# A change to a kernel

A Trainium2 kernel in raw Bass. Each change is traced through the code before it is run; then its result is given, and at the end why.

## The inputs

From the reference program:

~~~python
D_MODEL = 1024
BATCH = 1
SEQ = 256
DEPTH = 2
CHUNK = 64
Q_BLOCK = 128
LN_EPS = 1e-5
DEEPNORM_ALPHA = (2 * DEPTH) ** 0.25
DEEPNORM_BETA = (8 * DEPTH) ** -0.25
D_FF = 2816
FFN_RES = 0.5
H_A = 8
HD_A = 64
ROT_A = HD_A // 4
ROPE_THETA = 500000.0
A_W = H_A * 2 * HD_A
H_B = 16
P_B = 64
D_INNER = H_B * P_B
G_B = 2
N_B = 128
CONV_B = 4
CONV_DIM = D_INNER + 2 * G_B * N_B
H_C = 16
HD_C = 64
C_W = H_C * HD_C
N_BRANCH = 3
BR_W = 1024
_SEGMENTS = (A_W, A_W, A_W, D_INNER, CONV_DIM, H_B, C_W, C_W, C_W, N_BRANCH * D_MODEL)
SPLIT_POINTS = tuple(int(v) for v in np.cumsum(_SEGMENTS)[:-1])
N_IN = int(sum(_SEGMENTS))
DEPTH_2 = 1
D_MIX = D_MODEL
HEAD_DIM = 64
GDN_HEADS = (D_MIX // 2) // HEAD_DIM
GDN_WIDTH = GDN_HEADS * HEAD_DIM
CONV_K = 4
SWA_Q_HEADS = (D_MIX // 2) // HEAD_DIM
SWA_KV_HEADS = 2
SWA_GROUP = SWA_Q_HEADS // SWA_KV_HEADS
SWA_Q_WIDTH = SWA_Q_HEADS * HEAD_DIM
SWA_KV_WIDTH = SWA_KV_HEADS * HEAD_DIM
WINDOW = 128
BLOCK = 128
N_GROUPS = 4
def setup_inputs(seed=0):
    out = dict(first_inputs(seed))
    for name, value in second_inputs(seed + 1).items():
        if name != "x":
            out[name + "_2"] = value
    return out
def setup_inputs(seed=0):
    import zlib
    import numpy as np
    out = dict(_drawn_inputs(seed))
    spreads = {}
    factors = {'gate_bias': 8.0,
     'diff_lambda': 3.077,
     'diff_subln_g': 8.0,
     'ssm_conv_b': 7.289,
     'ssm_D': 8.0,
     'ssm_norm_g': 8.0,
     'b_ada_2': 4.749,
     'gdn_out_norm_2': 3.968,
     'q_norm_2': 8.0,
     'k_norm_2': 8.0,
     'sinks_2': 64.0,
     'b_group_2': 24.557,
     'b_router_2': 27.769}
    for name, (base, spread) in spreads.items():
        noise = np.random.default_rng([zlib.crc32(name.encode()), seed]).standard_normal(out[name].shape)
        drawn = base * np.exp(spread * noise) if base else spread * noise
        out[name] = jnp.asarray(drawn.astype(out[name].dtype))
    for name, factor in factors.items():
        out[name] = (out[name] * factor).astype(out[name].dtype)
    return out
~~~

## The kernel

This version passes the check below. Parts that the changes do not touch are left out, as marked.

~~~python
from contextlib import ExitStack
import numpy as np
import concourse.bass as bass
from concourse import mybir
F32 = mybir.dt.float32
F32R = mybir.dt.float32r
I32 = mybir.dt.int32
ACT = mybir.ActivationFunctionType
ALU = mybir.AluOpType
AX = mybir.AxisListType
P = 128
TT = 2
TOK = P * TT
# ... lines 14 to 24 left out
HA, HDA, ROT_A = 8, 64, 16
# ... lines 26 to 28 left out
HC, HDC = 16, 64
# ... lines 30 to 37 left out
W2 = dict(qkv=0, z=3 * G2W, ab=4 * G2W, sq=4 * G2W + 2 * H2, skv=5 * G2W + 2 * H2)
# ... lines 39 to 42 left out
R_XBC, R_GATES, R_QKC, R_MT, R_BRT, ROOM = 2048, 5192, 6984, 7240, 13128, 17224
R_SPARE = ROOM - D
CONSTS = {}
def shape_constants():
    p = np.arange(P)[:, None]
    j = np.arange(P)[None, :]
    parts = [
        ("ident", p == j),
# ... lines 51 to 73 left out
    at, cols = 0, []
# ... lines 75 to 81 left out
def build(nc, A, out, stop=99):
# ... lines 83 to 102 left out
    room = sb("room", [P, ROOM])
    ps = ctx.enter_context(nc.psum_tensor("ps", [P, 8, 512], F32))
    def const(name, rows=P):
        at, n = CONSTS[name]
        return consts[0:rows, at:at + n]
    ident = const("ident")
    def view(t, at, *dims):
        n = int(np.prod(dims))
        names = " ".join(f"d{i}" for i in range(len(dims)))
        return t[:, at:at + n].rearrange(f"p ({names}) -> p {names}", **{f"d{i}": d for i, d in enumerate(dims)})
# ... lines 113 to 115 left out
    brT = [over(f"brT_{part}", [P, KT, TOK], "room", R_BRT + 2048 * i) for i, part in enumerate(("hi", "lo"))]
# ... lines 117 to 123 left out
    def view_bank(b, *dims):
        names = " ".join(f"d{i}" for i in range(len(dims)))
        n = int(np.prod(dims))
        return ps[:, b, 0:n].rearrange(f"p ({names}) -> p {names}", **{f"d{i}": d for i, d in enumerate(dims)})
# ... lines 128 to 187 left out
    class ToFeatures:
# ... lines 189 to 194 left out
        def pe(self, pe, kp, bank):
            for kk in range(2):
                for t in range(TT):
                    k, at = 2 * kp + kk, kk * TOK + t * P
                    ins = pe.transpose(ps[:, bank, at:at + P], self.src[:, t, k * P:(k + 1) * P], ident)
            ins.then_inc(feat_turned, 1)
        def act(self, act, kp, bank):
            act.wait_ge(feat_turned, self.value(kp))
            nc.scalar.copy(self.dst[0][:, 2 * kp:2 * kp + 2, :], view_bank(bank, 2, TOK)).then_inc(feat_rounded, 1)
        def dve(self, dve, kp, bank):
            dve.wait_ge(feat_rounded, self.value(kp))
            k = slice(2 * kp, 2 * kp + 2)
            nc.vector.tensor_tensor(self.dst[1][:, k, :], view_bank(bank, 2, TOK), self.dst[0][:, k, :], ALU.subtract).then_inc(feat_split, 1)
# ... lines 208 to 225 left out
    class Dense:
# ... lines 227 to 251 left out
        def pe(self, pe, c, half, tiles=(0, 1)):
# ... lines 253 to 279 left out
        def source(self, part):
            b = self.banks[part]
            return ps[:, b:b + 1, 0:self.n] if self.kind == "tok" else view_bank(b, 2, TOK)
# ... lines 283 to 291 left out
    class Gated:
# ... lines 293 to 313 left out
        def down_pieces(self, u, c):
            def pieces(slot, i):
                rows = self.down_rows(u if i is None else i * 2 + u, c)
                return (raw[slot][:, 0:512], rows[:, 0:512]), (raw[slot][:, 512:], rows[:, 512:])
# ... lines 318 to 353 left out
        def pe(self, pe):
# ... lines 355 to 366 left out
            def turn_hidden(u, i):
                for t in range(TT):
                    pe.wait_ge(hid_done, self.halves(u, t, i))
                    for k in range(2):
                        ins = pe.transpose(ps[:, 6 + t, k * P:(k + 1) * P], hid[:, t, k * P:(k + 1) * P], ident)
                    ins.then_inc(hid_turned, 1)
            def down_half(ch, c, t, first):
                w = [v[:] for v in (hi[ch.hi_slot], lo[ch.slot])]
                for half in range(2):
                    cols = slice(half * 512, (half + 1) * 512)
# ... lines 377 to 477 left out
    class ModulationPieces:
# ... lines 479 to 481 left out
        rows = room[0:72, R_SPARE:R_SPARE + P]
# ... lines 483 to 485 left out
        def load_columns(self, act):
            at = 0
            for name, n in (("c_2", KT), ("b_ada_2", 6 * KT), ("norm_mix_2", KT), ("norm_ffn_2", KT)):
                act.dma_start(self.rows[at:at + n], A[name].rearrange("z (k p) -> (z k) p", p=P)).then_inc(self.rows_par, 16)
                at += n
        def turn_pe(self, pe):
            pe.wait_ge(self.rows_par, 64)
            pe.transpose(ps[:, 7, 0:72], self.rows, ident[0:72, 0:72]).then_inc(self.turned, 1)
# ... lines 494 to 498 left out
    class Gap:
# ... lines 500 to 505 left out
        def rows(self, k):
            return room[:, k * ADA_COLS:(k + 1) * ADA_COLS]
        def sp(self, sp, k):
# ... lines 509 to 511 left out
            sp.dma_start(self.rows(k), w[:, k, at:at + ADA_COLS]).then_inc(pieces.full[k % 2], 16)
        def pool(self, pool):
            for k in range(KT):
                pool.wait_ge(pieces.full[k % 2], (self.first * 4 + k // 2 + 1) * 16)
                if k == 0:
                    pool.wait_ge(pieces.turned, 2)
                    await_at_least(pool, pieces.summed, self.first)
                    nc.gpsimd.tensor_scalar(pieces.acc, self.rows(k), cols2[:, k:k + 1], None, ALU.mult).then_inc(pieces.multiplied, 1)
                else:
                    nc.gpsimd.tensor_scalar(self.rows(k), self.rows(k), cols2[:, k:k + 1], None, ALU.mult)
                    pool.drain()
                    nc.gpsimd.tensor_tensor(pieces.acc, pieces.acc, self.rows(k), ALU.add).then_inc(pieces.multiplied, 1)
# ... lines 524 to 534 left out
    class Norm:
        def __init__(self, l, nth, source, r, g, b, before, gap, turned=True):
# ... lines 537 to 548 left out
        def dve(self, dve):
# ... lines 550 to 567 left out
            dve.wait_ge(ln_squared, n)
            V.tensor_scalar(small[:, 30:31], small[:, 29:30], 1.0 / D, LN_EPS, ALU.mult, ALU.add)
            V.tensor_scalar(small[:, 31:32], mv[:, 1:2], LN_EPS, None, ALU.add).then_inc(pow_asked, 1)
            V.scalar_tensor_tensor(out=y[:, 1, :], in0=x[:, 1, :], scalar=mv[:, 0:1], in1=ln_par[:, 0, :], op0=ALU.subtract, op1=ALU.mult)
            dve.drain()
            dve.wait_ge(pow_done, self.power)
            for q in range(4):
                c = slice(q * D // 4, (q + 1) * D // 4)
                for t in range(TT):
                    ins = V.scalar_tensor_tensor(out=x[:, t, c], in0=y[:, t, c], scalar=small[:, 32 + t:33 + t], in1=ln_par[:, 1, c],
                                                 op0=ALU.mult, op1=ALU.add)
                ins.then_inc(ln_done, 1)
            if self.toT is not None:
                for kp in range(4):
                    self.toT.dve(dve, kp, kp)
            if self.gap is not None:
                self.gap.dve(dve)
        def pool(self, pool):
            pool.wait_ge(pow_asked, self.power)
            nc.gpsimd.tensor_tensor(small[:, 32:34], small[:, 30:32], const("minus_half")[:, 0:2], ALU.pow).then_inc(pow_done, 1)
        def pe(self, pe):
            if self.gap is not None:
                self.gap.pe(pe)
            if self.toT is not None:
                for kp in range(4):
                    pe.wait_ge(ln_done, self.number * 4 + kp + 1)
                    self.toT.pe(pe, kp, kp)
        def act(self, act):
            n, spare = self.number + 1, room[:, R_SPARE:R_SPARE + D]
            act.wait_ge(ln_added, n)
            nc.scalar.activation(spare, x[:, 0, :], ACT.Identity, scale=-1.0 / D, accum_out=small[:, 28:29]).then_inc(ln_mean, 1)
            act.drain()
            nc.scalar.activation(spare, x[:, 0, :], ACT.Square, bias=small[:, 28:29], accum_out=small[:, 29:30]).then_inc(ln_squared, 1)
            if self.toT is not None:
                for kp in range(4):
                    self.toT.act(act, kp, kp)
    w_mix = lambda l: layer_of(A["w_mix_in"], l)
    half_added, gate_par = sem("branch_added"), sem("gate_par")
    class Merge:
        def __init__(self, l, nth, r):
            self.l, self.nth, self.r = l, nth, r
            self.wb = A["w_branch"][l:l + 1, r].rearrange("z k n -> (z k) n")
            self.gates = merged if nth == 0 else view(room, R_GATES, TT, D)
            self.gate, self.branch = [], []
        def plan_gate(self, half):
            def bias(pe, half=half):
                pe.wait_ge(gate_par, (self.l * 3 + self.nth + 1) * 16)
                for t in range(TT):
                    pe.matmul(ps[:, self.gate[half].banks[t], :], const("ones", 1), gate_row[:, half * 512:(half + 1) * 512], start=True, stop=False)
            self.gate.append(Dense("tok", w_mix(self.l), C_G + self.r * D + half * 512, 512, xT, bias=bias, evacs=(2, 0)))
            return self.gate[-1]
        def plan_branch(self, half, gate):
            self.branch.append(Dense("tok", self.wb, half * 512, 512, brT, gate=gate, evacs=(0, 2)))
            return self.branch[-1]
        def load(self, pool):
            pool.dma_start(gate_row[:], A["gate_bias"][self.l:self.l + 1, self.r, :]).then_inc(gate_par, 16)
        def added(self, half):
            return self.l * 4 + (self.nth - 1) * 2 + half + 1
        def act(self, act, half):
            cols = slice(half * 512, (half + 1) * 512)
            b = self.gate[half]
            act.wait_ge(used, b.done)
            if self.nth == 2:
                act.wait_ge(half_added, self.added(half) - 2)
            for t in range(TT):
                nc.scalar.activation(self.gates[:, t, cols], ps[:, b.banks[t], :], ACT.Sigmoid).then_inc(evac_act, 1)
        def dve(self, dve, half):
            cols = slice(half * 512, (half + 1) * 512)
            b = self.branch[half]
            dve.wait_ge(used, b.done)
            dve.wait_ge(evac_act, self.gate[half].evac_act)
            for t in range(TT):
                nc.vector.tensor_tensor(self.gates[:, t, cols], self.gates[:, t, cols], ps[:, b.banks[t], :], ALU.mult).then_inc(evac_dve, 1)
            if self.nth:
                dve.drain()
                nc.vector.tensor_tensor(merged[:, :, cols], merged[:, :, cols], self.gates[:, :, cols], ALU.add).then_inc(half_added, 1)
    class DiffAttention:
        par, lam_sum, lam_exp = sem("a_par"), sem("a_lam_sum"), sem("a_lam_exp")
        roped, q_turned, k_turned, qT_done, kT_done = (sem(f"a_{n}") for n in ("roped", "q_turned", "k_turned", "qT", "kT"))
        scored, masked, exped, mixed = sem("a_scored"), sem("a_masked"), sem("a_exped"), sem("a_mixed")
# ... lines 648 to 654 stand in the diff
        sq = view(room, R_BRT + 3680, TT, P)
        pr = view(room, R_BRT + 3936, 2, HDA)
        w = [scratch[:, 384 * e:384 * (e + 1)] for e in range(2)]
        wT = [view(scratch, 768 + 384 * e, 3, P) for e in range(2)]
        s0, s1 = ([sm[:, a:b].rearrange("p (m k) -> p m k", m=2) for sm in (room[:, R_BRT + 2048 + 768 * e:R_BRT + 2816 + 768 * e] for e in range(2))]
                  for a, b in ((0, 256), (256, 768)))
        squares = st[:, 0:16]
        subln = vecs[:, 0:2 * HDA]
        lam4 = view(vecs, 128, 4, HDA)
        def __init__(self, l):
            self.l = l
            plan.powers += 1
            self.power = plan.powers
        def nth(self, h):
            return self.l * HA + h + 1
        def load(self, pool):
            pool.dma_start(self.subln, A["diff_subln_g"][self.l:self.l + 1, :].partition_broadcast(P)).then_inc(self.par, 16)
            pool.dma_start(vecs[:, 128:384], A["diff_lambda"].rearrange("l a d -> l (a d)")[self.l:self.l + 1, :].partition_broadcast(P)).then_inc(self.par, 16)
        def pool(self, pool):
            pool.wait_ge(pow_asked, self.power)
            nc.gpsimd.tensor_tensor(self.st[:, 32:48], self.st[:, 16:32], const("minus_half")[:, 0:16], ALU.pow).then_inc(pow_done, 1)
        def turn_heads(self, pe, h):
            if h == 0:
                pe.wait_ge(self.roped, self.l + 1)
# ... lines 679 to 688 stand in the diff
            pe.wait_ge(self.qT_done, self.nth(h))
            pe.wait_ge(self.kT_done, self.nth(h))
            await_at_least(pe, self.masked, self.nth(h - 1))
# ... lines 692 to 698 stand in the diff
            pe.wait_ge(self.mixed, self.nth(h))
            for b in range(3):
                ins = pe.transpose(ps[:, self.BANK_Q, b * P:(b + 1) * P], self.w[h % 2][:, b * P:(b + 1) * P], ident)
            ins.then_inc(self.w_turned, 1)
        def outputs(self, pe, h):
            pe.wait_ge(self.wT_done, self.nth(h))
            out, wT, v = view_bank(self.BANK_K, 2, P), self.wT[h % 2], self.qkv[:, 2, :, h * P:(h + 1) * P]
            pe.matmul(out[:, 0, :], wT[:, 0, :], v[:, 0, :], start=True, stop=True)
            pe.matmul(out[:, 1, :], wT[:, 1, :], v[:, 0, :], start=True, stop=False)
            pe.matmul(out[:, 1, :], wT[:, 2, :], v[:, 1, :], start=False, stop=True).then_inc(self.out_done, 1)
        def act_lambda(self, act):
            act.wait_ge(self.lam_sum, self.l + 1)
# ... lines 711 to 717 stand in the diff
            at = 0
            for t in range(TT):
                keys = (t + 1) * P
                for m in range(2):
                    c = 2 * t + m
                    ins = nc.scalar.activation(self.sm[e][:, at:at + keys], self.sm[e][:, at:at + keys], ACT.Exp,
                                               bias=self.hs[e][:, c:c + 1], accum_out=self.hs[e][:, 4 + c:5 + c])
                    at += keys
            ins.then_inc(self.exped, 1)
        def act_wT(self, act, h):
            act.wait_ge(self.w_turned, self.nth(h))
            nc.scalar.copy(self.wT[h % 2], view_bank(self.BANK_Q, 3, P)).then_inc(self.wT_done, 1)
        def act_out(self, act, h):
            act.wait_ge(self.out_done, self.nth(h))
            out = view_bank(self.BANK_K, TT, P)
            nc.scalar.copy(br[:, :, h * P:(h + 1) * P], out)
            for t in range(TT):
                ins = nc.scalar.activation(self.sq[:, t, :], out[:, t, :], ACT.Square, accum_out=self.squares[:, 2 * h + t:2 * h + t + 1])
            ins.then_inc(self.squared, 1)
        def dve_rope(self, dve):
            V, half = nc.vector, ROT_A // 2
            for t in range(TT):
                maps = self.qkv[:, 0:2, t, :].rearrange("p j (m d) -> p j m d", d=HDA)
                a, b = maps[:, :, :, 0:half], maps[:, :, :, half:ROT_A]
                cos, sin = (bc(const(c)[:, t * half:(t + 1) * half].unsqueeze(1).unsqueeze(1), [P, 2, 16, half]) for c in ("cos_a", "sin_a"))
                ac, bs, bcs, as_ = (view(room, R_BRT + 256 * (4 * t + i), 2, 16, half) for i in range(4))
                V.tensor_tensor(ac, a, cos, ALU.mult)
                V.tensor_tensor(bs, b, sin, ALU.mult)
                V.tensor_tensor(bcs, b, cos, ALU.mult)
                V.tensor_tensor(as_, a, sin, ALU.mult)
                dve.drain()
                V.tensor_tensor(a, ac, bs, ALU.subtract)
                V.tensor_tensor(b, bcs, as_, ALU.add)
            dve.drain()
            dve.sem_inc(self.roped, 1)
        def dve_lambda(self, dve):
            V, st, l = nc.vector, self.st, self.l
            dve.wait_ge(self.par, l * 32 + 32)
            V.tensor_tensor(self.pr, self.lam4[:, 0:4:2, :], self.lam4[:, 1:4:2, :], ALU.mult)
            dve.drain()
            V.tensor_reduce(st[:, 50:52], self.pr, AX.X, ALU.add).then_inc(self.lam_sum, 1)
            V.tensor_copy(st[:, 56:57], const("lam_init")[:, l:l + 1])
            V.tensor_copy(st[:, 57:58], const("one_minus_lam")[:, l:l + 1])
            dve.drain()
            V.tensor_scalar(self.subln, self.subln, st[:, 57:58], None, ALU.mult)
            dve.wait_ge(self.lam_exp, l + 1)
            V.tensor_tensor(st[:, 54:55], st[:, 53:54], st[:, 52:53], ALU.subtract)
            dve.drain()
            V.tensor_tensor(st[:, 55:56], st[:, 54:55], st[:, 56:57], ALU.subtract)
# ... lines 767 to 777 stand in the diff
            dve.drain()
            V.tensor_reduce(self.hs[e][:, 0:2], self.s0[e], AX.X, ALU.max, negate=True)
            V.tensor_reduce(self.hs[e][:, 2:4], self.s1[e], AX.X, ALU.max, negate=True).then_inc(self.masked, 1)
        def dve_mix(self, dve, h):
            V, e, st = nc.vector, h % 2, self.st
            hs, w = self.hs[e], self.w[e]
            dve.wait_ge(self.exped, self.nth(h))
            V.reciprocal(hs[:, 8:12], hs[:, 4:8])
            dve.drain()
            V.tensor_scalar(hs[:, 12:16], hs[:, 8:12], st[:, 55:56], None, ALU.mult)
            V.tensor_scalar(w[:, 0:P], self.s0[e][:, 0, :], hs[:, 8:9], None, ALU.mult)
            V.tensor_scalar(w[:, P:3 * P], self.s1[e][:, 0, :], hs[:, 10:11], None, ALU.mult)
            dve.drain()
            V.scalar_tensor_tensor(out=w[:, 0:P], in0=self.s0[e][:, 1, :], scalar=hs[:, 13:14], in1=w[:, 0:P], op0=ALU.mult, op1=ALU.add)
            V.scalar_tensor_tensor(out=w[:, P:3 * P], in0=self.s1[e][:, 1, :], scalar=hs[:, 15:16], in1=w[:, P:3 * P],
                                   op0=ALU.mult, op1=ALU.add).then_inc(self.mixed, 1)
        def dve_moments(self, dve):
            dve.wait_ge(self.squared, self.nth(HA - 1))
            nc.vector.tensor_scalar(self.st[:, 16:32], self.squares, 1.0 / P, LN_EPS, ALU.mult, ALU.add).then_inc(pow_asked, 1)
        def dve_scale(self, dve):
            dve.wait_ge(pow_done, self.power)
            for h in range(HA):
                for t in range(TT):
                    head = br[:, t, h * P:(h + 1) * P]
                    ins = nc.vector.scalar_tensor_tensor(out=head, in0=head, scalar=self.st[:, 32 + 2 * h + t:33 + 2 * h + t], in1=self.subln,
                                                         op0=ALU.mult, op1=ALU.mult)
            ins.then_inc(self.ready, 1)
    class StickBreaking:
        scored, absed, logged, stay, summed, shifted, weighed, out_done, copied = (
            sem(f"c_{n}") for n in ("scored", "abs", "log", "stay", "summed", "shifted", "weighed", "out", "copied"))
        PAIRS = HC // 2
        qk = view(room, R_QKC, 16, TOK)
        v = view(room, R_QKC + 4096, TT, D)
        z, lg = ([view(t, at + 768 * j, 2, 384) for t, at in ((scratch, 0), (room, R_GATES))] for j in range(2))
        def __init__(self, l):
            self.l = l
        def nth(self, j):
            return self.l * self.PAIRS + j + 1
        def scores(self, pe, j):
            g = j % 2
            if j > 1:
                pe.wait_ge(self.copied, self.nth(j - 2))
            q, k = self.qk[:, j, :], self.qk[:, 8 + j, :]
            for e in range(2):
                rows, bank = slice(e * HDC, (e + 1) * HDC), ps[:, 2 * g + e, :]
                pe.matmul(bank[:, 0:TOK], k[rows, 0:P], q[rows], start=True, stop=True)
                ins = pe.matmul(bank[:, TOK:384], k[rows, P:TOK], q[rows, P:TOK], start=True, stop=True)
            ins.then_inc(self.scored, 1)
        def sums(self, pe, j):
            g = j % 2
            pe.wait_ge(self.stay, self.nth(j))
            for e in range(2):
                bank = ps[:, 2 * g + e, :]
                pe.matmul(bank[:, 0:384], const("from_"), self.lg[g][:, e, :], start=True, stop=False)
                ins = pe.matmul(bank[:, P:TOK], const("ones"), self.lg[g][:, e, TOK:384], start=False, stop=True)
            ins.then_inc(self.summed, 1)
        def out(self, g):
            return ps[:, 2 * g:2 * g + 2, 384:512]
        def outputs(self, pe, j):
            g = j % 2
            pe.wait_ge(self.weighed, self.nth(j))
            out = self.out(g)
            for e in range(2):
                cols = slice(e * HDC, (e + 1) * HDC)
                a, v = self.z[g][:, e, :], self.v[:, :, j * P + e * HDC:j * P + (e + 1) * HDC]
                pe.matmul(out[:, 0, cols], a[:, 0:P], v[:, 0, :], start=True, stop=True)
                pe.matmul(out[:, 1, cols], a[:, P:TOK], v[:, 0, :], start=True, stop=False)
                ins = pe.matmul(out[:, 1, cols], a[:, TOK:384], v[:, 1, :], start=False, stop=True)
            ins.then_inc(self.out_done, 1)
        def act_log(self, act, j):
            g = j % 2
            act.wait_ge(self.absed, self.nth(j))
            nc.scalar.activation(self.lg[g], self.lg[g], ACT.Exp, scale=-1.0)
            act.drain()
            nc.scalar.activation(self.lg[g], self.lg[g], ACT.Ln, bias=1.0).then_inc(self.logged, 1)
        def act_weights(self, act, j):
            g = j % 2
            act.wait_ge(self.shifted, self.nth(j))
            nc.scalar.activation(self.z[g], self.z[g], ACT.Exp).then_inc(self.weighed, 1)
        def act_out(self, act, j):
# ... lines 858 to 877 left out
    class Convolve:
# ... lines 879 to 903 left out
        def act_silu(self, act, g):
            act.wait_ge(self.added, self.n + g + 1)
            cs = slice(self.group(g)[0], self.group(g)[-1] + 1)
# ... lines 907 to 910 left out
    class Scan:
# ... lines 912 to 931 left out
        sums = view(small, 208, TT, GB, 2)
# ... lines 933 to 954 left out
        def turn_taps(self, pe, bank):
            pe.wait_ge(self.par, (self.l + 1) * 80)
            pe.transpose(ps[:, bank, 0:self.N_PAR], self.raw, ident[0:self.N_PAR, 0:self.N_PAR]).then_inc(self.cw_turned, 1)
# ... lines 958 to 962 left out
        def turn_x(self, pe, t):
            for c in range(8):
                if t == 0 and c % 4 == 0:
                    pe.wait_ge(self.convolve.done, self.convolve.n + c // 4 + 1)
                ins = pe.transpose(ps[:, 2 * t + c // 4, (c % 4) * P:(c % 4 + 1) * P], self.conv[:, c, t * P:(t + 1) * P], ident)
# ... lines 968 to 991 left out
        def outputs(self, pe, q):
# ... lines 993 to 996 left out
            for h in range(4):
                cols = slice((4 * q + h) * PB, (4 * q + h + 1) * PB)
# ... lines 999 to 1034 left out
        def dve_cum(self, dve, bank):
            V = nc.vector
            dve.wait_ge(self.cum, self.l + 1)
            V.tensor_copy(self.tab[:, 2:4, :], view_bank(bank, 3, HB)[:, 0:2, :])
            dve.drain()
            V.tensor_tensor(self.tab[:, 4, :], self.tab[:, 2, :], view_bank(bank, 3, HB)[:, 2, :], ALU.subtract).then_inc(self.cum_done, 1)
# ... lines 1041 to 1050 left out
        def dve_overlaps(self, dve):
            V = nc.vector
            dve.wait_ge(self.cb, self.l + 1)
            for g in range(GB):
                c3 = view_bank(g, 3, P)
# ... lines 1056 to 1059 left out
        def dve_exponents(self, dve, q):
# ... lines 1061 to 1063 left out
            for h in range(4):
                cols = slice(h * P, (h + 1) * P)
# ... lines 1066 to 1073 left out
        def dve_finish(self, dve, q):
            V = nc.vector
            dve.wait_ge(self.out_done, self.nth(q))
            cols = slice(q * 256, (q + 1) * 256)
            V.tensor_tensor(br[:, :, cols], view_bank(self.bank(q), TT, 256), self.xs[:, :, cols], ALU.add).then_inc(self.finished, 1)
# ... lines 1079 to 1090 left out
        def dve_scale(self, dve):
            dve.wait_ge(pow_done, self.power)
            dve.wait_ge(self.norm_par, (self.l + 1) * 16)
            for t in range(TT):
                for g in range(GB):
                    part = slice(g * D // GB, (g + 1) * D // GB)
# ... lines 1097 to 1114 left out
        def pe(self, pe, which, tiles=(0, 1)):
# ... lines 1116 to 1128 left out
    class Mixer:
        STICK = 5
        def __init__(self, l, turn_x):
# ... lines 1132 to 1136 left out
            qkv, qk_c, v_c = DiffAttention.qkv, StickBreaking.qk, StickBreaking.v
            self.proj_a = [Dense("tok", w, C_QA + c * 512, 512, xT, gate=turn_x if c == 0 else None,
                                 dst=lambda t, c=c: qkv[:, c // 2, t:t + 1, c % 2 * 512:(c % 2 + 1) * 512]) for c in range(6)]
# ... lines 1140 to 1628 left out
    class Modulation:
        done, spread = sem("mod_done"), sem("mod_spread")
        def pe(self, pe):
            pe.wait_ge(self.done, 1)
            for g in range(2):
                for k in range(KT):
                    ins = pe.matmul(ps[:, 2 * g + k // 4, (k % 4) * P:(k % 4 + 1) * P], mod[:, 2 + 3 * g, k:k + 1].to_broadcast([P, P]), ident,
# ... lines 1636 to 1649 left out
    class Modulate:
# ... lines 1651 to 1665 left out
        def dve(self, dve):
# ... lines 1667 to 1674 left out
            for q in range(4):
                c = slice(q * D // 4, (q + 1) * D // 4)
# ... lines 1677 to 1679 left out
            for kp in range(4):
                k = slice(2 * kp, 2 * kp + 2)
# ... lines 1682 to 1688 left out
        def pe(self, pe):
            for kp in range(4):
                pe.wait_ge(self.normed, self.g * 4 + kp + 1)
                for kk in range(2):
                    for t in range(TT):
                        k, at = 2 * kp + kk, kk * TOK + t * P
                        ins = pe.transpose(ps[:, kp, at:at + P], merged[:, t, k * P:(k + 1) * P], ident)
# ... lines 1696 to 1713 left out
    class Project:
        def __init__(self):
            plan.pair = 0
            plan.released = {0: (), 1: ()}
            self.blocks = [Dense("feat", w_2, W2["qkv"] + c * 512, 512, xT, dst=lambda f, c=c: xbc[:, c * 4 + f:c * 4 + 4:2, CONV - 1:]) for c in range(3)]
# ... lines 1719 to 1740 left out
    class DeltaRule:
# ... lines 1742 to 1758 left out
        kT, kbT, qT = ([view(room, 6144 + 3072 * e + 1024 * n, 8, P)[0:HD2] for e in range(2)] for n in range(3))
# ... lines 1760 to 1790 left out
        def pe(self, pe):
            n_par = CT * CONV
            pe.wait_ge(self.par, 16)
            pe.transpose(ps[:, 7, 0:n_par], self.raw, ident[0:n_par, 0:n_par]).then_inc(self.cw_turned, 1)
# ... lines 1795 to 1798 left out
            for t in range(TT):
                for c in range(CT):
                    if t == 0 and c % 4 == 0:
                        pe.wait_ge(self.convolve.done, self.convolve.n + c // 4 + 1)
                    ins = pe.transpose(ps[:, 3 * t + c // 4, (c % 4) * P:(c % 4 + 1) * P], self.conv[:, c, t * P:(t + 1) * P], ident)
# ... lines 1804 to 1806 left out
            for e in range(2):
# ... lines 1808 to 1810 left out
                for n, src in enumerate((self.k_, self.kb, self.q_)):
                    for t, h in heads:
                        pe.transpose(ps[0:HD2, 2 * n + t, h * P:(h + 1) * P], head(src, t, e, h), ident)
                for h in range(4):
                    ins = pe.transpose(ps[0:HD2, 6, h * P:(h + 1) * P], head(self.qg, 1, e, h), ident)
                ins.then_inc(self.split, 1)
            for e in range(2):
# ... lines 1818 to 1820 left out
                for t, h in heads:
                    s, cols = 4 * t + h, slice(h * P, (h + 1) * P)
                    pe.matmul(ps[:, t, cols], self.tab[:, 0, t, 4 * e + h:4 * e + h + 1].to_broadcast([P, P]), const("upto"), start=True, stop=True)
                    pe.matmul(ps[:, 2 + t, cols], self.kT[e][:, s, :], self.kbT[e][:, s, :], start=True, stop=True)
                    ins = pe.matmul(ps[:, 4 + t, cols], self.kT[e][:, s, :], self.qT[e][:, s, :], start=True, stop=True)
# ... lines 1826 to 1833 left out
            def update(e, both):
                for t, h in heads:
                    s, cols = 4 * t + h, slice(h * P, (h + 1) * P)
# ... lines 1837 to 1840 left out
            for e in range(2):
                pe.wait_ge(self.level, e + 1)
                l_times_t(e, lambda s: ident)
# ... lines 1844 to 1858 left out
            cols = lambda h: slice(h * HD2, (h + 1) * HD2)
# ... lines 1860 to 1887 left out
        def act(self, act):
# ... lines 1889 to 1909 left out
            for e in range(2):
                act.wait_ge(self.split, e + 1)
                nc.scalar.copy(self.kT[e], ps[0:HD2, 0:2, :].rearrange("p a (h n) -> p (a h) n", n=P))
                nc.scalar.copy(self.qgT[e], view_bank(6, 4, P)[0:HD2]).then_inc(self.splitT, 1)
# ... lines 1914 to 1917 left out
            with act.Fori(0, LEVELS - 1) as v:
                for e in range(2):
                    act.wait_ge(self.lt, v * 2 + (e + 3))
                    nc.scalar.copy(self.LT[e][:, 0:4, :], view_bank(4 * e, 4, P)).then_inc(self.lt0_done, 1)
            for e in range(2):
                act.wait_ge(self.u0, e + 1)
                nc.scalar.copy(self.wT[e], view_bank(4 * e + 1, 4, P)[0:HD2]).then_inc(self.wT_done, 1)
            for e in range(2):
                act.wait_ge(self.out_done, e + 1)
                nc.scalar.copy(br[:, :, 256 * e:256 * (e + 1)], view_bank(4 * e, TT, 256))
            act.drain()
            act.sem_inc(self.copied, 1)
        def dve(self, dve):
# ... lines 1931 to 1946 left out
            G = view_bank(6, 2, TT, H2)
# ... lines 1948 to 1976 left out
            for e in range(2):
                dve.wait_ge(self.split, e + 1)
                V.tensor_copy(self.kbT[e], big(2)[0:HD2])
                V.tensor_copy(self.qT[e], big(4)[0:HD2]).then_inc(self.splitT, 1)
# ... lines 1981 to 1996 left out
            eye = bc(ident.unsqueeze(1), [P, 8, P])
            def copy_lt(e):
                V.tensor_copy(self.LT[e][:, 4:8, :], view_bank(4 * e + 1, 4, P)).then_inc(self.lt1_done, 1)
# ... lines 2000 to 2055 left out
    class WindowAttention:
        roped, angles_done, trig_done = sem("s_roped"), sem("s_angles"), sem("s_trig")
        turned, qT_done, kT_done, scored, masked, exped = (sem(f"s_{n}") for n in ("turned", "qT", "kT", "scored", "masked", "exped"))
# ... lines 2059 to 2067 left out
        qT = [view(room, 8192 + 1280 * g, H2 // KV2, TOK)[0:HD2] for g in range(2)]
        kT = [room[0:HD2, 8192 + 1280 * g + 1024:8192 + 1280 * (g + 1)] for g in range(2)]
        bank = (5, 0)
        ss, rs_ = small[:, 0:20], small[:, 20:40]
        nmx, sums, esink, inv = ([view(small, 48 + 8 * (2 * i + g), TT, H2 // KV2) for g in range(2)] for i in range(4))
# ... lines 2073 to 2077 left out
        def pe(self, pe):
            pe.wait_ge(self.roped, 1)
            carry(pe)
            for g in range(KV2):
                for h in range(self.GQ):
                    for t in range(TT):
                        at = (h % 2) * TOK + t * P
                        pe.transpose(ps[0:HD2, 2 * g + h // 2, at:at + P], self.qk[:, t, g * self.GQ + h, :], ident)
                for t in range(TT):
                    ins = pe.transpose(ps[0:HD2, 4 + g, t * P:(t + 1) * P], self.qk[:, t, H2 + g, :], ident)
                ins.then_inc(self.turned, 1)
            for g in range(KV2):
                b = self.bank[g]
                pe.wait_ge(self.qT_done, g + 1)
                pe.wait_ge(self.kT_done, KV2)
                for h in range(self.GQ):
                    pe.matmul(ps[:, b, h * P:(h + 1) * P], self.qT[g][:, h, 0:P], self.kT[g][:, 0:P], start=True, stop=True)
                    ins = pe.matmul(ps[:, b + 1 + h // 2, (h % 2) * TOK:(h % 2 + 1) * TOK], self.qT[g][:, h, P:TOK], self.kT[g], start=True, stop=True)
                ins.then_inc(self.scored, 1)
            for g in range(KV2):
                b = self.bank[g]
                pe.wait_ge(self.weighed, g + 1)
                for h in range(self.GQ):
                    pe.transpose(ps[:, b, h * P:(h + 1) * P], self.s0[g][:, h, :], ident)
                    for n in range(2):
                        ins = pe.transpose(ps[:, b + 1 + n, h * P:(h + 1) * P], self.s1[g][:, h, n * P:(n + 1) * P], ident)
# ... lines 2104 to 2119 left out
        def act(self, act):
            for g in range(KV2):
                act.wait_ge(self.turned, g + 1)
                nc.scalar.mul(self.qT[g], ps[0:HD2, 2 * g:2 * g + 2, :].rearrange("p a (h n) -> p (a h) n", n=TOK), HD2 ** -0.5).then_inc(self.qT_done, 1)
# ... lines 2124 to 2132 left out
            for g in range(KV2):
                act.wait_ge(self.out_done, g + 1)
                nc.scalar.copy(br[:, :, G2W + 256 * g:G2W + 256 * (g + 1)], view_bank(3 + g, TT, 256))
# ... lines 2136 to 2167 left out
        def dve(self, dve):
# ... lines 2169 to 2202 left out
            for g in range(KV2):
                dve.wait_ge(self.turned, g + 1)
                V.tensor_copy(self.kT[g], ps[0:HD2, 4 + g, 0:TOK]).then_inc(self.kT_done, 1)
            for g in range(KV2):
# ... lines 2207 to 2209 left out
                V.tensor_tensor(s0, view_bank(self.bank[g], self.GQ, P), causal, ALU.add)
# ... lines 2211 to 2236 left out
    class Router:
# ... lines 2238 to 2269 left out
        def dve(self, dve):
            V = nc.vector
            dve.wait_ge(self.logits_done, 1)
            V.tensor_tensor(self.lg, view_bank(4, TT, ROUTE), bc(router_b.unsqueeze(1), [P, TT, ROUTE]), ALU.add)
# ... lines 2274 to 2354 left out
    def _(sp):
        sp.dma_start(ident, A["shape_constants"][:, 0:P]).then_inc(in_par, 16)
# ... lines 2357 to 2444 left out
~~~

## The check

Each version is built for the chip and then run in the instruction-level simulator with its race detector on. The run must end, and the outputs must be finite and agree with the reference within bounds. A version can fail by a data race, a semaphore race, a deadlock, NaN or inf, wrong values, a read of memory that it has not written, or a refusal by the build. The simulator fills memory that was never written with NaN and refuses most reads of bytes that still belong to an earlier tile.

## Change 1, to the kernel above

~~~diff
--- before.py
+++ after.py
@@ -648,7 +648,7 @@
         w_turned, wT_done, out_done, squared, ready = (sem(f"a_{n}") for n in ("w_turned", "wT", "out", "squared", "ready"))
         BANK_Q, BANK_K, BANK_S = 0, 1, 2
         qkv = view(room, 0, 3, TT, D)
-        qT, kT = ([view(room, R_BRT + 1024 * e + 512 * j, 2, TOK)[0:HDA] for e in range(2)] for j in range(2))
+        qT, kT = ([room[:, R_BRT + 512 * e + 256 * j:R_BRT + 512 * e + 256 * (j + 1)] for e in range(2)] for j in range(2))
         sm = [room[:, R_BRT + 2048 + 768 * e:R_BRT + 2816 + 768 * e] for e in range(2)]
         st = room[:, R_BRT + 3584:R_BRT + 3648]
         hs = [room[:, R_BRT + 3648 + 16 * e:R_BRT + 3664 + 16 * e] for e in range(2)]
@@ -679,10 +679,8 @@
             else:
                 pe.wait_ge(self.squared, self.nth(h - 2))
             for j, s in enumerate((self.q_turned, self.k_turned)):
-                for m in range(2):
-                    for t in range(TT):
-                        ins = pe.transpose(ps[0:HDA, j, m * TOK + t * P:m * TOK + (t + 1) * P],
-                                           self.qkv[:, j, t, h * P + m * HDA:h * P + (m + 1) * HDA], ident)
+                for t in range(TT):
+                    ins = pe.transpose(ps[:, j, t * P:(t + 1) * P], self.qkv[:, j, t, h * P:(h + 1) * P], ident)
                 ins.then_inc(s, 1)
         def scores(self, pe, h):
             e = h % 2
@@ -692,7 +690,8 @@
             for t in range(TT):
                 keys = (t + 1) * P
                 for m in range(2):
-                    ins = pe.matmul(ps[:, self.BANK_S + t, m * keys:(m + 1) * keys], self.qT[e][:, m, t * P:(t + 1) * P], self.kT[e][:, m, 0:keys],
+                    rows = slice(m * HDA, (m + 1) * HDA)
+                    ins = pe.matmul(ps[:, self.BANK_S + m, t * P:t * P + keys], self.qT[e][rows, t * P:(t + 1) * P], self.kT[e][rows, 0:keys],
                                     start=True, stop=True)
             ins.then_inc(self.scored, 1)
         def turn_weights(self, pe, h):
@@ -711,7 +710,7 @@
             nc.scalar.activation(self.st[:, 52:54], self.st[:, 50:52], ACT.Exp).then_inc(self.lam_exp, 1)
         def act_qT(self, act, h):
             act.wait_ge(self.q_turned, self.nth(h))
-            nc.scalar.mul(self.qT[h % 2], view_bank(self.BANK_Q, 2, TOK)[0:HDA], HDA ** -0.5).then_inc(self.qT_done, 1)
+            nc.scalar.mul(self.qT[h % 2], ps[:, self.BANK_Q, 0:TOK], HDA ** -0.5).then_inc(self.qT_done, 1)
         def act_exp(self, act, h):
             e = h % 2
             act.wait_ge(self.masked, self.nth(h))
@@ -767,11 +766,11 @@
             dve.drain()
         def dve_kT(self, dve, h):
             dve.wait_ge(self.k_turned, self.nth(h))
-            nc.vector.tensor_copy(self.kT[h % 2], view_bank(self.BANK_K, 2, TOK)[0:HDA]).then_inc(self.kT_done, 1)
+            nc.vector.tensor_copy(self.kT[h % 2], ps[:, self.BANK_K, 0:TOK]).then_inc(self.kT_done, 1)
         def dve_mask(self, dve, h):
             V, e, mask = nc.vector, h % 2, const("chunk_add")
             dve.wait_ge(self.scored, self.nth(h))
-            b0, b1 = view_bank(self.BANK_S, 2, P), view_bank(self.BANK_S + 1, 2, TOK)
+            b0, b1 = ps[:, self.BANK_S:self.BANK_S + 2, 0:P], ps[:, self.BANK_S:self.BANK_S + 2, P:P + TOK]
             V.tensor_tensor(self.s0[e], b0, bc(mask.unsqueeze(1), [P, 2, P]), ALU.add)
             V.tensor_copy(self.s1[e][:, :, 0:P], b1[:, :, 0:P])
             V.tensor_tensor(self.s1[e][:, :, P:TOK], b1[:, :, P:TOK], bc(mask.unsqueeze(1), [P, 2, P]), ALU.add)
~~~

### Trace

1. Hunks in diff order.
 - Layout: `qT`, `kT` go from `[64, 2, 256]` views (512 columns each) to `[128, 256]` slices of `room` at `R_BRT + 512*e + 256*j`.
 - `turn_heads`: two 128x128 transposes per j replace four 128x64 ones; output is `ps[:, j, t*P:(t+1)*P]`, banks 0 and 1.
 - `scores`: bank is now `BANK_S + m`, columns `t*P : t*P+keys`, operands are rows `m*64:(m+1)*64`.
 - `act_qT`: reads `ps[:, 0, 0:256]`.
 - `dve_kT`: reads `ps[:, 1, 0:256]`.
 - `dve_mask`: `b0`, `b1` become slices across banks 2 and 3. No semaphore or wait changes.

2. Layout offsets. e=0: q at 0..255, k at 256..511. e=1: q at 512..767, k at 768..1023, all from `R_BRT`. The next tenants are `sm` at 2048..3583, `st` at 3584..3647, `hs` at 3648..3679, `sq` from 3680 and `pr` from 3936. The four slices are disjoint and end below all of these. The comprehension uses `room` and `R_BRT`, as `sm` does, and no class-level name.

3. Do the newly used partitions 64..127 at 0..1023 collide with an owner that the half-height views avoided? `dve_rope` puts temporaries at `R_BRT + 256 * (4 * t + i)`, 0..2047, on all 128 partitions. It ends with `dve.drain()` and `dve.sem_inc(self.roped, 1)`. `turn_heads(0)` waits `pe.wait_ge(self.roped, self.l + 1)`; ACT writes `qT` only after `q_turned`, and DVE writes `kT` after `k_turned`. Both writes follow the rope. `brT` also covers this range on all partitions, so its boundary with the rope existed at full height. Its scheduling is in left-out lines, but the new slices start later than the rope and end with the same scores.

4. Reuse by parity. Head 2 writes `qT[0]` again. Its `q_turned` comes from a transpose behind `pe.wait_ge(self.squared, self.nth(0))`. `squared` for head 0 follows `out_done`, `wT_done`, `w_turned`, `mixed`, `exped`, `masked` and `scored` of head 0. Thus the head 0 reads are finished. The same chain serves h=7 against h=5. Closed by that `squared` wait.

5. Transpose contents. For h=3, j=0, t=1 the input is `qkv[:, 0, 1, 384:512]`, 128 tokens by 128 features, and `ident` is 128x128. Output row r is feature 384+r, columns 128..255 are tokens of tile 1. Row 64m+d is therefore map m, feature d, which matches the rope grouping `(m d)` with d=64. After t=0 and t=1, columns 0..255 of all 128 rows are written; `then_inc` sits on the t=1 transpose, and matmuls complete in program order according to the Trainium skill's TensorE page. Each j still raises its semaphore once, so `nth(h)` counts hold.

6. Banks 0 and 1. Does writing partitions 64..127 meet a reader of that half that was not ordered before? The other A users of these banks are the weight transposes (`ps[:, self.BANK_Q, ...]`), their copy by `act_wT`, the outputs, and `act_out`; each spans all 128 partitions and so already met the old writes in the lower quadrants. Columns shrink from 512 to 256. The old waits therefore order the new footprint: `squared` covers both the `wT` copy and the output reads, and `scores` waits `qT_done` and `kT_done`. The calling order of the stages is left out and is not edited.

7. Copies. `act_qT`: output `[128, 256]`, input `[128, 256]`, fp32 PSUM to SBUF, legal on ScalarE. `dve_kT`: same shape on VectorE. All 128 rows were written in step 5, so nothing unwritten is read.

8. `scores` by hand.
 - t=0, m=0: lhsT `qT[e][0:64, 0:128]`, rhs `kT[e][0:64, 0:128]`, output bank 2, columns 0..127.
 - t=0, m=1: rows 64..127, bank 3, columns 0..127.
 - t=1, m=0: queries 128..255, keys 0..255, bank 2, columns 128..383.
 - t=1, m=1: rows 64..127, bank 3, columns 128..383.
 Contraction partitions match on both operands, and start 64 is a permitted tile row. Each output is at most 256 fp32 columns and ends at 384, inside a 512-column bank.

9. Do two row tiles meet in one bank? The skill's PSUM page says that TensorE writes from different row tiles into one bank and quadrant at once collide. Row tile 0 writes only bank 2 and row tile 64 writes only bank 3, by `self.BANK_S + m`. With the old bank choice `BANK_S + t`, rows 64 would have met rows 0 in the same bank; the hunk moves both together. The other PE work of `DiffAttention` is full-height transposes and the `outputs` matmuls, into banks 0 and 1; what stands next to a head's scores depends on the left-out stage order. The next head's scores stand behind `masked`. Closed.

10. Does the second `start=True` in bank 2 spoil the t=0 result? It clears written-bits, leaves data, and t=0 is a complete single-matmul group. Columns 0..127 and 128..383 are disjoint, and no later accumulation uses the t=0 bits. Both regions keep their values.

11. Bank 2 formerly used columns 0..255, now 0..383. Reader and writer ordering within A: PE waits `await_at_least(pe, self.masked, self.nth(h - 1))`, and `masked` is raised on the second reduce, after the drain that follows all three PSUM reads. DVE waits `self.scored`, raised on the last matmul, m=1, t=1, which finishes last. No unprinted use of columns 256..383 of bank 2 can be judged, though a separate concurrent user of that bank would already conflict by bank.

12. `dve_mask`. `b0 = ps[:, 2:4, 0:128]` has shape `[128, 2, 128]`, index m: the t=0 scores. `b1 = ps[:, 2:4, 128:384]` is `[128, 2, 256]`: the t=1 scores with keys 0..255. `s0[e]` is `[128, 2, 128]` and `s1[e]` `[128, 2, 256]`, so map order agrees. The `chunk_add` mask goes on all of `b0` and on `b1[:, :, 128:256]`, PSUM columns 256..383, which are keys 128..255 of queries 128..255. Columns 128..255 are copied unmasked, correct for earlier keys. Each DVE operation has one PSUM tensor input, the mask being SBUF. The partition dimension is dim 0; the bank step of 512 is along the partition.

13. Downstream: `act_exp` walks `sm[e]` as 128, 128, 256, 256 with c = 2t+m, matching `hs[0:2]` from `s0` and `hs[2:4]` from `s1`. `dve_mix` takes `s0[:, 1]` and `s1[:, 1]` as the second map, still m=1. The scale `HDA ** -0.5` is still applied once, to q only. The dot product still runs over 64 features per map, so values agree.

14. Weighing: no fault was found. The riskiest new access is the matmul on rows 64..127 beside the one on rows 0..63; it closes with `ps[:, self.BANK_S + m, t * P:t * P + keys]`, one bank per row tile. The second is the full-height write over the rope temporaries, closed by `pe.wait_ge(self.roped, self.l + 1)`. What remains is the unprinted stage order, which the change leaves alone. The forecast is a pass.

Verdict before the run: it passes the check (chance of passing: 94 in 100).

### Result

The version passed the check. It also gave the right result on a Trainium2 chip.

## Why change 1 passed

A near version failed with a data race:

~~~text
PsumBankConflict: PSUM bank conflict (core 0): PE WRITE(ps) and the earlier PE WRITE(ps) both use PSUM bank 2, partitions 0-31, and nothing orders them: the earlier instruction is PE instruction #1174 and engine PE is only synchronized with PE instructions through #1161. PSUM collision: two Tensor Engine matmuls from different row tiles (stationary operands at SBUF partitions 0 and 64, tiling mode 64x128) write the same PSUM bank quadrant (partitions 0-127 and 0-127) without ordering. The PE array runs different row tiles of one tiling mode concurrently; on trn2 this is NRT error 1004 (PSUM_COLLISION) at 4 or more fp32 columns per matmul and silently wrong sums at 1-2 columns.
[cut]
~~~

From that version to this one:

~~~diff
--- before.py
+++ after.py
@@ -692,5 +692,5 @@
                 for m in range(2):
                     rows = slice(m * HDA, (m + 1) * HDA)
-                    ins = pe.matmul(ps[:, self.BANK_S + t, m * keys:(m + 1) * keys], self.qT[e][rows, t * P:(t + 1) * P], self.kT[e][rows, 0:keys],
+                    ins = pe.matmul(ps[:, self.BANK_S + m, t * P:t * P + keys], self.qT[e][rows, t * P:(t + 1) * P], self.kT[e][rows, 0:keys],
                                     start=True, stop=True)
             ins.then_inc(self.scored, 1)
@@ -771,5 +771,5 @@
             V, e, mask = nc.vector, h % 2, const("chunk_add")
             dve.wait_ge(self.scored, self.nth(h))
-            b0, b1 = view_bank(self.BANK_S, 2, P), view_bank(self.BANK_S + 1, 2, TOK)
+            b0, b1 = ps[:, self.BANK_S:self.BANK_S + 2, 0:P], ps[:, self.BANK_S:self.BANK_S + 2, P:P + TOK]
             V.tensor_tensor(self.s0[e], b0, bc(mask.unsqueeze(1), [P, 2, P]), ALU.add)
             V.tensor_copy(self.s1[e][:, :, 0:P], b1[:, :, 0:P])
~~~

The most fragile place is the pair of score matmuls. The new layout puts map 0 of q and k on partitions 0..63 and map 1 on 64..127, so `rows = slice(m * HDA, (m + 1) * HDA)` makes consecutive matmuls use different row tiles, with no wait between them. The PSUM skill page and the message state the deciding rule: different row tiles of one tiling mode must not write one bank and quadrant unordered, since the array runs them concurrently.

The near version wrote `self.BANK_S + t`. At t=0 both maps wrote bank 2, at columns 0..127 and 128..255. Its message names bank 2, stationary operands at partitions 0 and 64, and tiling mode 64x128. Which head the instruction came from is not stated; the t=0 pair is the likely one.

This version writes `ps[:, self.BANK_S + m, t * P:t * P + keys]`: row tile 0 only ever writes bank 2 and row tile 64 only bank 3. Within a bank t=0 fills columns 0..127 and t=1 fills 128..383, so neither result overwrites the other. `dve_mask` follows with `b0` at columns 0..127 and `b1` at 128..383 of both banks, so the middle index stays the map and the mask still falls on the diagonal blocks. The earlier kernel kept both maps on partitions 0..63, so its scores used one row tile and `BANK_S + t` was safe.

The trace in hindsight. Step 9 decided it: it named the row-tile hazard, tied it to `BANK_S + t`, and closed it with `BANK_S + m`; the near run confirms that rule. Step 12 recounts correctly: `b0` is `[128, 2, 128]`, `b1` is `[128, 2, 256]`, with `b1[:, :, 128:256]` at bank columns 256..383. Steps 3, 6 and 11 leaned on left-out code: the `brT` scheduling, the stage order and other users of bank 2. Step 9's account of neighbouring PE work also rests on unprinted stage order. The pass settles those doubts for the simulator, and the correct result on the chip agrees.

To carry over. When a matmul operand moves to a second partition half so that consecutive matmuls use different row tiles, check that different row tiles of one tiling mode do not write one PSUM bank and quadrant or that the writes are ordered, and that every reader follows the new bank and column layout.
